# A change to a kernel

A Trainium2 kernel in raw Bass. Each change is traced through the code before it is run; then its result is given, and at the end why.

## The inputs

From the reference program:

~~~python
D_MODEL = 1024
BATCH = 1
SEQ = 256
DEPTH = 2
CTX_LEN = 256
GRID_W = 64
N_EVEN = (DEPTH + 1) // 2
N_ODD = DEPTH // 2
EPS = 1e-6
MLA_HEADS = 8
QK_NOPE = 64
QK_ROPE = 32
QK_HEAD = QK_NOPE + QK_ROPE
V_HEAD = 64
Q_LORA = 256
KV_LORA = 128
MLA_WIDTH = MLA_HEADS * V_HEAD
ROPE_BASE = 10000.0
ATTN_BLOCK = 128
S5_WIDTH = 512
S5_GROUP = 16
S5_GROUPS = S5_WIDTH // S5_GROUP
S5_STATE = 64
S5_MIN_STEP = 1e-3
S5_MAX_STEP = 1e-1
EVEN_IN = Q_LORA + KV_LORA + QK_ROPE + S5_WIDTH
EVEN_OUT = MLA_WIDTH + S5_WIDTH
HY_WIDTH = D_MODEL
FILT_EMB = 33
FILT_BANDS = (FILT_EMB - 1) // 2
FILT_HIDDEN = 64
SHORT_CONV = 3
HY_MIN_DECAY = -math.log(1e-2) / 1.5
HY_MAX_DECAY = -math.log(1e-2) / 0.3
N_EXPERTS = 64
TOP_K = 6
EXPERT_FF = 256
SHARED_FF = 256
ROUTE_SCALE = 2.5
MOE_BLOCK = 256
kernel_name = 'hybrid_mla_s5_hyena_moe_prefix_dit'
~~~

The reference program's inputs, by name, type and shape:

~~~text
x: float32 [1, 256, 1024]
c: float32 [1, 1024]
ctx: float32 [1, 256, 1024]
c_ctx: float32 [1024]
ada_w: float32 [2, 1024, 6144]
ada_b: float32 [2, 6144]
ev_w_in: float32 [1, 1024, 928]
mla_q_norm: float32 [1, 256]
mla_w_uq: float32 [1, 256, 768]
mla_kv_norm: float32 [1, 128]
mla_w_ukv: float32 [1, 128, 1024]
mla_q_qknorm: float32 [1, 96]
mla_k_qknorm: float32 [1, 96]
s5_lam_re: float32 [1, 2, 32, 64]
s5_lam_im: float32 [1, 2, 32, 64]
s5_log_step: float32 [1, 2, 32]
s5_b_re: float32 [1, 2, 32, 64, 16]
s5_b_im: float32 [1, 2, 32, 64, 16]
s5_c_re: float32 [1, 2, 32, 16, 64]
s5_c_im: float32 [1, 2, 32, 16, 64]
s5_d: float32 [1, 512]
s5_glu_w: float32 [1, 512, 512]
s5_glu_b: float32 [1, 512]
ev_w_out: float32 [1, 1024, 1024]
hy_w_in: float32 [1, 1024, 3072]
hy_conv_w: float32 [1, 3, 3072]
hy_conv_b: float32 [1, 3072]
hy_f_w1: float32 [1, 33, 64]
hy_f_b1: float32 [1, 64]
hy_f_w2: float32 [1, 64, 64]
hy_f_b2: float32 [1, 64]
hy_f_w3: float32 [1, 64, 2048]
hy_f_freq: float32 [1, 64]
hy_bias: float32 [1, 1024]
hy_w_out: float32 [1, 1024, 1024]
moe_router_w: float32 [2, 1024, 64]
moe_router_b: float32 [2, 64]
moe_w_gate: float32 [2, 64, 1024, 256]
moe_w_up: float32 [2, 64, 1024, 256]
moe_w_down: float32 [2, 64, 256, 1024]
moe_sh_gate: float32 [2, 1024, 256]
moe_sh_up: float32 [2, 1024, 256]
moe_sh_down: float32 [2, 256, 1024]
~~~

## The kernel

This version passes the check below. Parts that the changes do not touch are left out, as marked.

~~~python
import math
from contextlib import ExitStack
import numpy as np
import concourse.bass as bass
from concourse import mybir
F32 = mybir.dt.float32
U32 = mybir.dt.uint32
BF16 = mybir.dt.bfloat16
ALU = mybir.AluOpType
ACT = mybir.ActivationFunctionType
AX = mybir.AxisListType
P = 128
D = 1024
KD = D // P
L = 256
# ... lines 16 to 28 left out
NE, TOPK, FF = 64, 6, 256
ROUTE_SCALE = 2.5
HYW = 1024
FH, FE = 64, 33
# ... lines 33 to 43 stand in the diff
CTAB_STEPS = 24
DOWNS, SUMS = NG + 1, NG + 3
SPLIT = 3
SG = 4
NSETS = -(-NG // SG)
GU, HT, DN, ACC = 0, 1, 2, 4
# ... lines 50 to 52 left out
WEXP = KD * FF * 2 + (FF // P) * D
ADC = 512
NADC = 2 * 6 * D // ADC
# ... lines 56 to 69 left out
S5P, NS5P = offsets((("lre", NT5), ("lim", NT5), ("lst", NT5), ("br", NT5 * C5), ("bi", NT5 * C5),
                     ("cr", NT5 * C5), ("ci", NT5 * C5)))
CST, NCST = offsets((("ident", P), ("cos", L), ("sin", L), ("swap", QKH), ("eye16", C5), ("pick", 2 * HEADS - 1), ("fold", ROPE)))
# ... lines 73 to 86 stand in the diff
    def __call__(self, ins):
        self.n += 1
        ins.then_inc(self.own, 1)
        self.eng.wait_ge(self.own, self.n)
    def then(self, ins, name):
        self.counts[name] = self.counts.get(name, 0) + 1
        ins.then_inc(self.sem(name), 1)
        self.eng.wait_ge(self.sem(name), self.counts[name])
def program(nc, A):
    with ExitStack() as ctx:
        sems = {}
        def sem(name):
            if name not in sems:
                sems[name] = ctx.enter_context(nc.semaphore(name))
            return sems[name]
        NAR = 53200
        ar = ctx.enter_context(nc.sbuf_tensor("arena", [P, NAR], F32))
        ps = ctx.enter_context(nc.psum_tensor("ps", [P, 8, 512], F32))
# ... lines 105 to 130 left out
        hX = tiles(r_h, KD, L)
# ... lines 132 to 205 left out
        m2 = m1 + RING * WEXP
        wring = at(m1, RING * WEXP).rearrange("p (b n) -> p b n", b=RING)
# ... lines 208 to 216 left out
        sg, hh = at(m4 + L, FF), at(m4 + L + FF, FF)
        hT2 = tiles(m4 + L + 2 * FF, 2, P)
        r_mc = m4 + L + 2 * FF + 2 * P
# ... lines 220 to 222 left out
        selg = at(r_keep, 2 * SG * S).bitcast(BF16).rearrange("p (t g s) -> p t g s", t=2, g=SG)
        sel = at(r_sel, 4 * S).rearrange("p (b t s) -> p b t s", b=2, t=2)
        r_tab = r_sel + 4 * S
        pos = tiles(r_tab, 2, NE)
        rt = at(r_tab + 2 * NE, 4 * NE).rearrange("p (t e c) -> p t e c", t=2, c=2)
        wtab = at(r_tab + 6 * NE, NG)
# ... lines 229 to 232 left out
        order = at(r_tab + 8 * NE + 24, NE, 1).bitcast(U32)
        iota_last = at(r_tab + 9 * NE + 24, S)
        hot = [tiles(a, 2, P) for a in (r_sel, r_tab + 10 * NE + 24)]
        assert r_tab + 10 * NE + 24 + 2 * P <= rz
        def rt_at(i, n):
            base, first = (r_row, 0) if i < 16 else (r_keep + 8 * NE, 16) if i < 24 else (m2 + 2 * D, 24)
            return at(base + NE * (i - first), n)
# ... lines 240 to 242 left out
        NR = 4
        unsorted = rt_at(24, 2 * P).rearrange("p (k t) -> p k t", k=2)
        unsorted_t = rt_at(28, 2 * P).rearrange("p (k t) -> p k t", k=2)
        sorting = rt_at(32, P)
        loads, ahead = rt_at(34, NE), rt_at(35, NE)
        rank_at = rt_at(37, NE)
        own, rank, count, extent, crowded = (rt_at(0, NE)[:, i:i + 1] for i in range(5))
        oh_last = at(r_sel, L)
        rparts = rt_at(16, NE * NR).bitcast(BF16).rearrange("p (t e c) -> p t e c", t=2, c=NR)
        def mcst(name, i=0, n=None):
            a, w = MCST[name]
# ... lines 254 to 284 stand in the diff
            return ps[:, HT, a:a + 3 * NR * groups]
        def acc(k):
            return ps[:, ACC + k // 2, (k % 2) * L:(k % 2 + 1) * L]
        def most_tokens(li, eng):
            return eng.value_load(flags[:, li:li + 1], min_val=0, max_val=L + HALF)
# ... lines 290 to 317 left out
        HC = {"fc": h3 + 16384, "fs": h3 + 16640, "zemb": h3 + 17408, "ic": m2 + 4096, "is": m2 + 4608, "decay": m1}
# ... lines 319 to 332 left out
        def scol(li, j, k, m=0):
# ... lines 334 to 338 left out
        def near(i):
            return i - sum(j < i for j in FAR)
        def far_half(i, half):
            return tiles(FAR[i] + half * 4 * ADC, 4, ADC)
        def ada_chunk(pe, i):
            c, first, last_one = (i - FIRST, FIRST, LATER - 1) if i < LATER else (i - LATER, LATER + 1, NADC - 1)
# ... lines 345 to 351 left out
            if i in FAR:
                pe.wait_ge(sem("far_in"), 16 * (sum(j < i for j in FAR) + 1))
            for half in range(2):
                if i not in FAR:
                    pe.wait_ge(sem(f"ada_in{half}"), 16 * (near(i) - FIRST + 1))
                for k in range(4):
                    a = 2 * (GROUP - 1 - c)
                    w = far_half(i, half) if i in FAR else ada_half(i, half)
                    last = pe.matmul(ps[32 * k:32 * k + 2 * GROUP, 7, :], scz[:, 4 * half + k, a:a + 2 * GROUP], w[:, k],
                                     start=i == first and half == 0, stop=i == last_one and half == 1, skip_group_check=True)
# ... lines 362 to 393 left out
        def _(sp):
            def load(dst, src, name, n=16):
                sp.dma_start(dst, src).then_inc(sem(name), 16)
# ... lines 397 to 440 left out
            load(w_att[1], A["ev_w_out"][:, 1:4], "wout_in")
            ada_load(LATER - 1)
            sp.wait_ge(sem("pv_mm"), HEADS // 2)
# ... lines 444 to 452 stand in the diff
                load(at(r_mc, NMCST), A["mcst"], "rw_in")
            def moe_loads(li):
# ... lines 455 to 512 stand in the diff
                    load(hyw[:, 0], A["hy_w_in"][HYP[0]], "hyw_in0")
                sp.wait_ge(sem("dn_mm"), (li + 1) * DOWNS)
                sp.wait_ge(sem("hscr_out"), 16 * (li + 1))
                def more(s, i):
                    sp.wait_ge(sem(f"ov_d{li}"), i * OVD + OVD * NE * (s - 1) + 1)
                    e = sp.value_load(order[0:1, bass.ds(i, 1)], min_val=0, max_val=NE - 1)
# ... lines 519 to 525 stand in the diff
            sp.wait_ge(sem("att_mm"), 1)
            first_experts(0, (2,))
# ... lines 528 to 543 left out
            for name in ("ic", "is"):
# ... lines 545 to 557 left out
                ada_load((LATER + 4, LATER + 6, NADC - 1)[n - 3])
            sp.wait_ge(sem("hy_proj"), 4)
# ... lines 560 to 566 stand in the diff
            sp.wait_ge(sem("conv_mm"), KD)
            router_loads(1)
            sp.wait_ge(sem("conv_done"), 6)
            first_experts(1, (0,))
# ... lines 571 to 576 left out
        def _(pool):
# ... lines 578 to 587 left out
            ch.then(pool.tensor_copy(kh[NOPE:QKH], krl[NOPE:QKH].unsqueeze(1).broadcast_to([ROPE, HEADS, 2 * L])), "kr_copied")
# ... lines 589 to 600 left out
            a8, b8 = (v.unsqueeze(1).broadcast_to([P, XCH // 2, 2, NT5]) for v in (A8, B8))
# ... lines 602 to 604 left out
            for out in (est[:, 0:8], tree[:, 0:4], est[:, 0:2], st[:, 2:3]):
                n //= 2
                w1, w2 = wide[:, 0:n], wide[:, 8:8 + n]
                step(out, a.unsqueeze(1).broadcast_to([P, n, 2, NT5]), b.unsqueeze(1).broadcast_to([P, n, 2, NT5]),
# ... lines 609 to 619 left out
            def moe_pool(li):
# ... lines 621 to 625 left out
                pool.wait_ge(sem("tables_ready"), TABLES * (li + 1))
# ... lines 627 to 637 left out
        def _(pe):
            def mm(out, lhsT, rhs, start, stop, skip=False):
                return pe.matmul(out, lhsT, rhs, start=start, stop=stop, skip_group_check=skip)
            def idle_products(bank, n):
                for _ in range(n):
# ... lines 643 to 647 left out
            def token_norms(first, bank, use):
                for k in range(KD):
                    pe.wait_ge(sem("squared"), first + k + 1)
# ... lines 651 to 654 left out
            def spread_roots(bank, use):
                pe.wait_ge(sem("rr_ready"), use + 1)
                for t in range(2):
                    last = mm(ps[:, bank, L + t * P:L + (t + 1) * P], rr[:, t:t + 1].broadcast_to([P, P]), ident, True, True)
                last.then_inc(sem("norm_mm"), 1)
            def chunk_kernels(half):
# ... lines 661 to 666 left out
                for i in range(2):
                    for d in range(2):
                        j0 = 0 if d == 0 else 1
                        off = (2 * i + d) * TW
                        for b, tab in ((bdr, ctr), (bdi, ctn)):
# ... lines 672 to 857 left out
            def s5_outputs(p):
# ... lines 859 to 864 left out
                for d in range(2):
                    j0 = 1 - d
                    for r, tab in ((0, ctr), (1, ctn)):
                        for i in range(4):
                            for g in pair:
                                rows, gp = slice((g % 2) * N5, (g % 2 + 1) * N5), (8 * i + g) // 2
                                states = st[rows, 2:2 + XCH, r, 2 * gp] if d == 0 else stb[rows, :, r, gp]
                                last = mm(out_of(i, g), states, tab[rows, gp, d, j0:j0 + T5].rearrange("p j c -> p (j c)"), False, d == 1 and r == 1)
# ... lines 873 to 928 left out
            def moe_pe(li):
                def turn(out, in_, one, first):
                    return mm(out, in_, one, True, True) if first else pe.transpose(out, in_, one)
                def gate_up_of(n):
                    for k in range(KD):
                        if n == NG - 1 and k == KD // 2:
                            pe.wait_ge(sem("w_back"), 16 * 3 * (li + 1))
                        for c, rows in column_tiles(n):
                            last = mm(ps[rows, GU, :], xgT[n % 2][:, k, rows], gate_up(slot_of(c), k), k == 0, k == KD - 1)
# ... lines 938 to 940 left out
                def down_of(n, halves=range(2)):
                    for half in halves:
# ... lines 943 to 946 left out
                def pick_rows(n):
                    pe.wait_ge(sem("hot_ready"), li * NG + n + 1)
                    for k in range(KD):
                        for t in range(2):
                            last = mm(ps[:, DN + k // 4, (k % 4) * P:(k % 4 + 1) * P], rows_of[:, t, k * P:(k + 1) * P], hot[n % 2][:, t], t == 0, t == 1)
                    last.then_inc(sem("picked_mm"), 1)
                def to_tokens(n, ks):
                    for k in ks:
# ... lines 955 to 957 left out
                def last_to_tokens(ks):
                    for k in ks:
# ... lines 960 to 963 left out
                for k in range(KD):
                    pe.wait_ge(sem("hx_ready"), 2 * KD * li + k + 1)
                    last = mm(ps[NE * (k % 2):NE * (k % 2 + 1), 5, 0:L], rw[:, k], hX[:, k], k < 2, k >= KD - 2, skip=True)
                last.then_inc(sem("logits"), 1)
                def rows_turned(n):
                    t, c = n // 2, n % 2
                    for k in range(4):
                        last = pe.transpose(ps[:, n, k * P:(k + 1) * P], hX[:, 4 * c + k, t * P:(t + 1) * P], ident)
# ... lines 972 to 974 left out
                for t in range(2):
                    last = mm(ps[:, 5, L + t * NE:L + (t + 1) * NE], lt[:, t * P:(t + 1) * P], folded, True, True)
# ... lines 977 to 986 stand in the diff
                    for n in range(SG * q, min(SG * (q + 1), NG)):
                        c, m = columns_of(n)[0][0], len(columns_of(n))
                        for t in range(2):
                            last = mm(table_of(n)[:, 0:NR * m], selg[:, t, n % SG], rparts[:, t, c:c + m].rearrange("p e c -> p (e c)"), t == 0, t == 1, skip=True)
                    last.then_inc(sem("tab_mm"), 1)
                def shared_down(k):
                    for f in range(2):
                        last = mm(acc(k), w_down(SHARED, f, k // 4)[:, (k % 4) * P:(k % 4 + 1) * P], hTs[:, f], k == 0 and f == 0, False, skip=True)
                    return last
                shared_gate_up(0)
# ... lines 997 to 999 left out
                mm(ps[:, 0, 0:NE], mcst("tri"), m0, True, True)
                mm(ps[:, 0, NE:2 * NE], ones, m0, True, False)
                mm(ps[:, 0, NE:2 * NE], mcst("tri"), m1_, False, True)
                mm(ps[:, 0, 2 * NE:3 * NE], ones, m0, True, False)
                mm(ps[:, 0, 2 * NE:3 * NE], ones, m1_, False, True).then_inc(sem("route_mm"), 1)
                shared_gate_up(1, range(0, 4))
                pe.wait_ge(sem("route"), 4 * li + 2)
                for t in range(2):
                    last = pe.transpose(ps[:, 3, t * P:(t + 1) * P], unsorted[:, t], ident)
# ... lines 1009 to 1042 stand in the diff
                    if n >= 1:
                        pe.wait_ge(sem("h_done"), li * NG + n)
                    gate_up_of(n).then_inc(sem("gu_mm"), 1)
# ... lines 1046 to 1057 left out
                    if n < NSETS:
                        pe.wait_ge(sem("tables_ready"), TABLES * li + 2 + n)
# ... lines 1060 to 1070 left out
                    if t >= 0 and not whole(t):
                        pe.wait_ge(sem(f"w_dn{t % 2}"), 16 * down_loads(t, li))
                    if n == NG - 1:
                        down_of(n, (0,)).then_inc(sem("dn_mm"), 1)
                        down_of(n, (1,)).then_inc(sem("dn_mm"), 1)
                        break
                    down_of(n).then_inc(sem("dn_mm"), 1)
# ... lines 1078 to 1087 left out
                def more(s, i):
# ... lines 1089 to 1100 left out
                    for k in range(KD):
                        last = mm(ps[0:S, GU, :], xgT[0][:, k, 0:S], gate_up(0, k), k == 0, k == KD - 1)
# ... lines 1103 to 1123 left out
            def project(n, js=range(4)):
# ... lines 1125 to 1128 left out
                for m in range(js[0] * KD, (js[-1] + 1) * KD):
# ... lines 1130 to 1136 left out
                    last = mm(ps[:, 2 * (1 - n % 2) + j // 2, (j % 2) * L:(j % 2 + 1) * L], hyw[:, n % 3, k, j * P:(j + 1) * P], hX[:, k], k == 0 and j % 2 == 0, k == KD - 1, skip=True)
# ... lines 1138 to 1141 left out
            def halves(banks, mat, src, c, name):
# ... lines 1143 to 1235 left out
        def _(act):
# ... lines 1237 to 1370 left out
            def shifted(li, use, jsh):
                for k in range(KD):
                    act.wait_ge(sem("hx_scaled"), KD * use + k + 1)
                    f(hX[:, k], hX[:, k], ACT.Identity, bias=scol(li, jsh, k)).then_inc(sem("hx_ready"), 1)
            def moe_act(li):
# ... lines 1376 to 1389 left out
                act.wait_ge(sem("sh_gu"), 2 * li + 1)
                f(sgs, ps[:, 6, :], ACT.Silu).then_inc(sem("sh_sg"), 1)
                def picked_rows(n):
                    act.wait_ge(sem("picked_mm"), li * NG + n + 1)
                    f(xgT[n % 2][:, 0:4].rearrange("p k t -> p (k t)"), ps[:, DN, :], ACT.Copy).then_inc(sem("xt_act"), 1)
                picked_rows(0)
                for n in range(NG):
                    if n + 1 < NG and picked_ahead(n + 1):
                        picked_rows(n + 1)
                    act.wait_ge(sem("gu_mm"), li * NG + n + 1)
                    if n >= 1:
                        act.wait_ge(sem("h_done"), li * NG + n)
                    f(sg, ps[:, GU, 0:FF], ACT.Silu).then_inc(sem("sg_ready"), 1)
                    if n + 1 < NG and not picked_ahead(n + 1):
                        picked_rows(n + 1)
                    act.wait_ge(sem("dn_mm"), li * DOWNS + n + (1 if n < NG - 1 else 2))
# ... lines 1406 to 1412 left out
                def more(s, i):
                    act.wait_ge(sem(f"ov_p{li}"), i * OVP + OVP * NE * (s - 1) + 3)
                    f(sg[0:S], ps[0:S, GU, 0:FF], ACT.Silu).then_inc(sem(f"ov_a{li}"), 1)
# ... lines 1416 to 1466 left out
        def _(dve):
            ch = Chain(dve, sem("dve_chain"), sem)
            tt, ts, stt = dve.tensor_tensor, dve.tensor_scalar, dve.scalar_tensor_tensor
# ... lines 1470 to 1476 left out
            dve.tensor_reduce(cst("fold"), ident.rearrange("p (g m) -> p m g", m=ROPE), AX.X, ALU.add).then_inc(sem("cleared"), 1)
# ... lines 1478 to 1527 left out
            def normed(li, use, bank, jsh):
# ... lines 1529 to 1533 left out
                for k in range(KD):
                    stt(hX[:, k], xT[:, k], scol(li, jsh + 1, k), ps[:, bank, L:2 * L], M, M).then_inc(sem("hx_scaled"), 1)
            for k in range(KD):
                ts(hT[:, k, 0:L], hT[:, k, 0:L], scol(0, 1, k, 1), scol(0, 0, k, 1), M, AD).then_inc(sem("h_ctx"), 1)
# ... lines 1538 to 1575 left out
            def chunk_table(i):
                part, step = i // 6, i % 6
# ... lines 1578 to 1612 left out
            ch(tt(td, col("s5d", 0, GP, 32).rearrange("p (i q) -> p i q", q=4).unsqueeze(3).broadcast_to([32, 4, 4, C5]),
                  cst("eye16", 32).unsqueeze(1).unsqueeze(1).broadcast_to([32, 4, 4, C5]), M))
# ... lines 1615 to 1618 left out
            for half in range(2):
                dve.wait_ge(sem("kk_mm"), half + 1)
                src = ps[:, (0, 3)[half], :].rearrange("p (i d j c) -> p i d j c", d=2, j=T5, c=C5)
                gs = slice(2 * half, 2 * half + 2)
# ... lines 1623 to 1633 left out
            def rope(first, v):
                for b in range(4):
                    dve.wait_ge(sem("rot_mm"), first + b + 1)
                    ch.then(tt(turn_tmp[:, 2 * b:2 * b + 2], ps[0:QKH, turning[b], :].rearrange("p (h t) -> p h t", h=2),
                               cst("sin", QKH).unsqueeze(1).broadcast_to([QKH, 2, L]), M), "rope_done")
                ch(tt(v, v, cst("cos", QKH).unsqueeze(1).broadcast_to([QKH, HEADS, L]), M))
# ... lines 1640 to 1645 left out
            def pair_step(out, state, flipped, add, n):
                t1, t2 = wide[:, 0:n], out
                a, b = (v.unsqueeze(1).broadcast_to([P, n, 2, NT5]) for v in (A8, B8))
# ... lines 1649 to 1652 left out
            for n in range(2 * HEADS + 1):
                if n < 2 * HEADS:
                    dve.wait_ge(sem("scores_done"), n + 1)
                    ch(dve.tensor_reduce(at(r_st + 32, 1), ps[:, score_bank[n % 3], :], AX.X, ALU.max))
                    ch.then(ts(at(r_st + n, 1), at(r_st + 32, 1), -QKH ** -0.5, None, M), "max_done")
                if n >= 1:
# ... lines 1659 to 1661 left out
                    ch.then(ts(prob[:, k % 3], prob[:, k % 3], at(r_st + 33, 1), None, M), "prob_ready")
                if n in (2, 4):
                    half = slice((n - 2) * 4, (n - 2) * 4 + 8)
                    even, odd = est[:, XCH:NCH:2][:, half], est[:, XCH + 1:NCH:2][:, half]
                    flipped = est[:, XCH:NCH:2, ::-1][:, half]
                    a, b = (v.unsqueeze(1).broadcast_to([P, 8, 2, NT5]) for v in (A8, B8))
# ... lines 1668 to 1689 left out
            for li, j in ((0, 4), (1, 1)):
                ch(ts(mod[:, li, j], mod[:, li, j], 1.0, None, AD))
# ... lines 1692 to 1694 left out
            def moe_dve(li):
                normed(li, 2 * li, (4, 0)[li], 3)
# ... lines 1697 to 1705 stand in the diff
                dve.wait_ge(sem("rexp"), li + 1)
                ch(dve.memset(sorting, 0.0))
                def T(i, n=1):
                    return rt_at(i, NE * n)
                ch(ts(T(2, 2), T(2, 2), 1.0, None, AD))
# ... lines 1711 to 1713 left out
                def over_experts(v):
                    return v.unsqueeze(2).broadcast_to([P, 2, NE])
# ... lines 1716 to 1718 left out
                ch(tt(b_, s_, T(0).unsqueeze(1).broadcast_to([P, 2, NE]), AD))
# ... lines 1720 to 1722 left out
                ch(tt(eq, b_, over_experts(top[:, :, TOPK - 1]), ALU.is_equal))
                ch(dve.tensor_reduce(need, gt, AX.X, AD))
                ch(ts(need, need, -1.0, float(TOPK), M, AD))
# ... lines 1726 to 1730 left out
                ch(tt(w_, gt, s_, M))
                ch(dve.tensor_reduce(need, w_, AX.X, AD))
# ... lines 1733 to 1744 stand in the diff
                ch(dve.tensor_reduce(rank, ahead, AX.X, AD))
                for h in range(2):
# ... lines 1747 to 1770 stand in the diff
                          of_groups[:, :, :, 0].unsqueeze(3).broadcast_to([P, 2, n, S]), ALU.is_equal))
                    for t in range(2):
                        ins = tt(selg[:, t, g:g + n, S:].rearrange("p g (h s) -> p g h s", h=2), mcst("iota", 0, HALF).unsqueeze(1).unsqueeze(1).broadcast_to([P, n, 2, HALF]),
                                 of_groups[:, t, :, 1:3].unsqueeze(3).broadcast_to([P, n, 2, HALF]), ALU.is_equal)
                        ch(ins) if t == 0 else ch.then(ins, "sel_ready")
                def tables(q):
                    a, b = SG * q, min(SG * (q + 1), NG)
                    dve.wait_ge(sem("tab_mm"), NSETS * li + q + 1)
                    tab = table_of(a, b - a).rearrange("p (g c) -> p g c", c=3 * NR)
# ... lines 1780 to 1820 stand in the diff
                    ch(tt(small[:, t], small[:, t], shift[:, t], AD))
                def rest_of_rows(n):
                    dve.wait_ge(sem("y_act"), 2 * (li * NG + n) + 2)
                    tt(yb[:, 2], yr, yb[:, 1], SU).then_inc(sem("y_dve"), 1)
                for n in range(NG):
                    if n >= 1:
                        rest_of_rows(n - 1)
                    if n + 1 < NG and picked_ahead(n + 1):
                        picked_rows(n + 1)
                    if n >= 2:
                        dve.wait_ge(sem("sc_mm"), li * SUMS + n - 1)
                    ts(oh[:, n % 2] if n < NG - 1 else oh_last, mcst("iota", 0, L), tokf[:, n:n + 1], None, ALU.is_equal).then_inc(sem("oh_ready"), 1)
# ... lines 1833 to 1835 left out
                    stt(hh, sg, wtab[:, n:n + 1], ps[:, GU, FF:2 * FF], M, M).then_inc(sem("h_done"), 1)
                    if n + 1 < NG and not picked_ahead(n + 1):
                        picked_rows(n + 1)
                    if n + 2 < NG:
                        hot_columns(n + 2)
                    dve.wait_ge(sem("ht_mm"), li * NG + n + 1)
                    if n >= 1:
                        dve.wait_ge(sem("dn_mm"), li * DOWNS + n)
                    dve.tensor_copy(hT2.rearrange("p f t -> p (f t)"), ps[:, HT, 0:2 * P]).then_inc(sem("hT_ready"), 1)
                    if n == NG - 1:
                        dve.wait_ge(sem("dn_mm"), li * DOWNS + n + 1)
                        dve.tensor_copy(yr[:, 0:512], ps[:, DN, :]).then_inc(sem("y_dve"), 2)
                        break
                    dve.wait_ge(sem("dn_mm"), li * DOWNS + n + 1)
# ... lines 1850 to 1859 left out
                def more(s, i):
# ... lines 1861 to 1867 left out
                    oc(one_hot(sel[:, 0], iota_last if s == L // S else mcst("iota_more", (s - 1) * S, S), i))
                    oc(dve.tensor_copy(sel[:, 1, :, 0:2], rt[:, :, bass.ds(i, 1)].rearrange("p t e c -> p t (e c)")))
                    dve.wait_ge(ovp, i * OVP + OVP * base + 1)
                    found = ps[0:S, HT, 0:2]
                    oc(ts(ov[:, 1:2], found[:, 0:1], 0.0, mcst("beyond")[0:S], ALU.is_equal, M))
                    oc(tt(ov[:, 1:2], ov[:, 1:2], found[:, 0:1], AD))
                    oc(ts(ib[:, 0:1], ov[:, 1:2], -1.0, None, AD))
                    oc(dve.tensor_copy(ov[:, 0:1], found[:, 1:2]))
                    oc(ts(ov[:, 3:4], found[:, 0:1], -1.0, None, AD))
                    oc(dve.memset(ov[:, 2:3], 0.0))
                    oc(ts(ov_oh, mcst("iota", 0, L)[0:S], ov[:, 3:4], None, ALU.is_equal))
# ... lines 1879 to 1882 left out
                    oc(stt(hh[0:S], sg[0:S], ov[:, 0:1], ps[0:S, GU, FF:2 * FF], M, M))
# ... lines 1884 to 1894 left out
            def filter_argument(i):
# ... lines 1896 to 1899 left out
                ch(ts(a, ps[0:FH, 4 + i, 0:L], col("fb1" if i == 0 else "fb2", rows=FH), col("freq", rows=FH), AD, M))
                reduced(at(hsc, L, FH), a, t, 0)
                ch.then(ts(t, t, 0.0, None, M), "hid_arg")
# ... lines 1903 to 1914 left out
            def filter_ends(w):
                for c in range(2):
                    half = slice(c * 512, (c + 1) * 512)
# ... lines 1918 to 2016 left out
def columns(v):
# ... lines 2018 to 2041 left out
def hyena_constants():
# ... lines 2043 to 2048 left out
    C, S = np.cos(w).astype(np.float32), np.sin(w).astype(np.float32)
# ... lines 2050 to 2052 left out
    put("is", tiles_of(np.ascontiguousarray(S.T) / np.float32(L)))
# ... lines 2054 to 2127 left out
    A = {k[3:]: nc.dram_tensor(k, v.shape, mybir.dt.from_np(v.dtype), kind="ExternalInput").ap() for k, v in arrays.items()}
# ... lines 2129 to 2133 left out
~~~

## The check

Each version is built for the chip and then run in the instruction-level simulator with its race detector on. The run must end, and the outputs must be finite and agree with the reference within bounds. A version can fail by a data race, a semaphore race, a deadlock, NaN or inf, wrong values, a read of memory that it has not written, or a refusal by the build. The simulator fills memory that was never written with NaN and refuses most reads of bytes that still belong to an earlier tile.

## Change 1, to the kernel above

~~~diff
--- before.py
+++ after.py
@@ -33,11 +33,12 @@
 RING, FIRST_SLOT, SHARED = 6, 3, 2
 S, HALF = 64, 32
 STATIC = 4
-FIXED = STATIC + 1
-PAIRS = STATIC // 2
-NG = PAIRS + (NE - STATIC) // 3
-BIG = STATIC + NG - PAIRS
-TRIPLES = NG - PAIRS
+FIXED_COLUMNS = (0, 1, 2, 5)
+TRIPLES = (NE - 4) // 3
+NG = TRIPLES + 2
+LAST = TRIPLES
+MIDDLE = 12
+BIG = TRIPLES + 4
 LATE = 8
 FIRST, GROUP = 4, 12
 SECOND, FILL_AT, LATER = 9, 11, 16
@@ -73,14 +74,24 @@
 MCST, NMCST = offsets((("tri", P), ("iota", S), ("iota_more", L - S), ("tok", 2), ("row", 2), ("beyond", 1)))
 HCST, NHCST = offsets((("fc", 2 * L), ("fs", 2 * L), ("ic", 2 * L), ("is", 2 * L), ("decay", 2 * HYW), ("zemb", L)))
 def columns_of(n):
-    if n < PAIRS:
-        return [(2 * n, slice(0, S)), (2 * n + 1, slice(S, 2 * S))]
-    c = STATIC + 3 * (n - PAIRS)
+    if n in (0, MIDDLE):
+        c = 0 if n == 0 else NE - 2
+        return [(c, slice(0, S)), (c + 1, slice(S, 2 * S))]
+    c = 2 + 3 * (n - 1 - (n > MIDDLE))
     return [(c, slice(0, S)), (c + 1, slice(S, S + HALF)), (c + 2, slice(S + HALF, 2 * S))]
 def column_tiles(n):
     return [(c, slice(a, a + HALF)) for c, rows in columns_of(n) for a in range(rows.start, rows.stop, HALF)]
-def group_of(c):
-    return c // 2 if c < STATIC else PAIRS + (c - STATIC) // 3
+def slots_of(n):
+    if n in (0, MIDDLE):
+        return (FIRST_SLOT, FIRST_SLOT + 1) if n == 0 else (0, FIRST_SLOT)
+    if n < MIDDLE:
+        return (0, 3, 4) if n % 2 == 0 else (5, 1, SHARED)
+    return (0, 3, 1) if n % 2 == 0 else (5, 4, SHARED)
+SLOT, GROUP_OF, FREED_BY = {}, {}, {}
+for n in range(NG):
+    for slot, (c, _) in zip(slots_of(n), columns_of(n)):
+        FREED_BY[c] = max((GROUP_OF[b] for b in SLOT if SLOT[b] == slot), default=None)
+        SLOT[c], GROUP_OF[c] = slot, n
 class Chain:
     def __init__(self, eng, semaphore, sem):
         self.eng, self.own, self.sem, self.n, self.counts = eng, semaphore, sem, 0, {}
@@ -254,31 +265,34 @@
             return at(r_mc + a + i, w if n is None else n)
         def gate_up(slot, k):
             return wring[:, slot, k * 2 * FF:(k + 1) * 2 * FF]
+        def shared_quarter(c, k):
+            at_k = (c // 2) * KD * FF + k * FF + (c % 2) * P
+            return wring[:, SHARED, at_k:at_k + P]
         def w_down(slot, f, c):
             a = 2 * KD * FF + f * D + c * 512
             return wring[:, slot, a:a + 512]
         def down_aside(c):
-            return c % RING == SHARED + RING - FIRST_SLOT and c < 2 * RING
+            return c in (4, 4 + RING)
         def w_down_of(c, f, half):
             a = r_h + f * D + half * 512
             return at(a, 512) if down_aside(c) else w_down(slot_of(c), f, half)
-        def slot_of(e):
-            return (e + FIRST_SLOT) % RING
+        def slot_of(c):
+            return SLOT[c]
         def whole(t):
-            return LATE <= t < TRIPLES - 2
+            return LATE <= t < LAST
         def picked_ahead(n):
-            return LATE < n - PAIRS < TRIPLES - 1
+            return LATE < n - 1 < LAST
         def split_gate_up(c):
-            return RING <= c < STATIC + 9
+            return c == 4 or RING <= c < 14
         def down_loads(t, li):
             def loads(last):
-                return sum(0 if whole(i) else 2 if i == 0 else 3 for i in range(t % 2, last + 1, 2))
-            return li * loads(TRIPLES - 1) + loads(t)
+                return sum(0 if whole(i) else 2 if i < 2 else 3 for i in range(t % 2, last + 1, 2))
+            return li * loads(LAST - t % 2) + loads(t)
         def triple_loads(t, li):
             def loads(last):
                 return sum(2 if split_gate_up(c) else 1 for i in range(t % 2, last + 1, 2)
-                           for c in range(STATIC + 3 * i, STATIC + 3 * i + 3) if c >= FIXED)
-            return li * loads(TRIPLES - 1) + loads(t)
+                           for c, _ in columns_of(i + 1) if c not in FIXED_COLUMNS)
+            return li * loads(LAST - t % 2) + loads(t)
         TABLES = 1 + NSETS
         def table_of(n, groups=1):
             a = L + 3 * NR * (n % SG)
@@ -444,9 +458,14 @@
             sp.wait_ge(sem("wout_in"), 32)
             load(glu_w, A["glu_w"], "wout_in")
             load(w_s5, A["ev_w_out"][:, 4:], "wout_in")
+            def shared_load(li):
+                halves = A["w_shared"][li][:, 0:2 * KD * FF].rearrange("p (k h n) -> p h k n", k=KD, h=2)
+                for h in range(2):
+                    load(wring[:, SHARED, h * KD * FF:(h + 1) * KD * FF].rearrange("p (k n) -> p k n", n=FF), halves[:, h], "w_shared")
+                load(wring[:, SHARED, 2 * KD * FF:], A["w_shared"][li][:, 2 * KD * FF:], "w_shared")
             def first_experts(li, experts):
                 for e in experts:
-                    load(wring[:, slot_of(e)], A["w_experts"][li, e], f"w_pair{min(e // 2, 1)}")
+                    load(wring[:, slot_of(FIXED_COLUMNS[e])], A["w_experts"][li, e], f"w_pair{e // 2}")
             def router_loads(li):
                 load(rw, A["router_w"][li], "rw_in")
                 load(rt_at(0, NE), A["router_b"][li:li + 1].broadcast_to([P, NE]), "rw_in")
@@ -455,58 +474,53 @@
                 sp.wait_ge(sem("x_mixed"), KD * (li + 1))
                 if li == 0:
                     router_loads(0)
-                first_experts(li, (3, 4))
+                first_experts(li, (3,))
                 def expert_at(c):
                     return sp.value_load(order[0:1, c:c + 1], min_val=0, max_val=NE - 1)
                 GUW = 2 * KD * FF
                 FRONT = GUW // 2
                 def gate_up_part(columns, experts, t, front):
                     for c in columns:
-                        n = group_of(c - RING)
+                        n = FREED_BY[c]
                         if front and n < SPLIT:
                             sp.wait_ge(sem("gu_front"), li * SPLIT + n + 1)
                         else:
                             sp.wait_ge(sem("gu_mm"), li * NG + n + 1)
                         part = slice(0, FRONT) if front else slice(FRONT, GUW)
-                        name = "w_back" if t == TRIPLES - 1 and not front else f"w_gu{t % 2}"
+                        name = "w_back" if t == LAST and not front else f"w_gu{t % 2}"
                         load(wring[:, slot_of(c), part], A["w_experts"][li, experts[c]][:, part], name)
                 def half_loads(columns, experts, t, down):
                     part, name = (slice(GUW, WEXP), f"w_dn{t % 2}") if down else (slice(0, GUW), f"w_gu{t % 2}")
                     for c in columns:
-                        if c - RING >= 0:
-                            sp.wait_ge(sem("dn_mm" if down else "gu_mm"), li * (DOWNS if down else NG) + group_of(c - RING) + 1)
-                        else:
-                            sp.wait_ge(sem("sh_gu"), 2 * (li + 1))
-                        if down and down_aside(c - RING) and not down_aside(c):
+                        if FREED_BY[c] is not None:
+                            sp.wait_ge(sem("dn_mm" if down else "gu_mm"), li * (DOWNS if down else NG) + FREED_BY[c] + 1)
+                        if down and c == 4 + 2 * RING:
                             sp.wait_ge(sem("sh_down"), li + 1)
                         load(at(r_h, 2 * D) if down and down_aside(c) else wring[:, slot_of(c), part], A["w_experts"][li, experts[c]][:, part], name)
                 sp.wait_ge(sem("tables_ready"), TABLES * li + 1)
-                first = {c: expert_at(c) for c in range(FIXED, STATIC + 6)}
-                half_loads((5,), first, 0, False)
-                half_loads((5,), first, 0, True)
-                for front in (True, False):
-                    gate_up_part((6,), first, 0, front)
-                    gate_up_part((7,), first, 1, front)
-                half_loads((6,), first, 0, True)
-                half_loads((7,), first, 1, True)
-                gate_up_part((8, 9), first, 1, True)
-                gate_up_part((8, 9), first, 1, False)
-                half_loads((8, 9), first, 1, True)
-                for t in range(2, NG - PAIRS):
-                    triple = range(STATIC + 3 * t, STATIC + 3 * t + 3)
-                    experts = {c: expert_at(c) for c in triple}
-                    if t in (2, TRIPLES - 1):
-                        gate_up_part(triple, experts, t, True)
-                        gate_up_part(triple, experts, t, False)
-                        half_loads(triple, experts, t, True)
+                first = {3: expert_at(3)}
+                half_loads((3,), first, 0, False)
+                first[4] = expert_at(4)
+                half_loads((3,), first, 0, True)
+                for n, part in enumerate((slice(0, FRONT), slice(FRONT, GUW))):
+                    sp.wait_ge(sem("sh_gu"), 2 * li + n + 1)
+                    load(wring[:, SHARED, part], A["w_experts"][li, first[4]][:, part], "w_gu0")
+                half_loads((4,), first, 0, True)
+                for t in range(1, LAST + 1):
+                    columns = [c for c, _ in columns_of(t + 1) if c not in FIXED_COLUMNS]
+                    experts = {c: expert_at(c) for c in columns}
+                    if t in (1, 2, 3, LAST):
+                        gate_up_part(columns, experts, t, True)
+                        gate_up_part(columns, experts, t, False)
+                        half_loads(columns, experts, t, True)
                         continue
                     if whole(t):
-                        for c in triple:
-                            sp.wait_ge(sem("dn_mm"), li * DOWNS + group_of(c - RING) + 1)
+                        for c in columns:
+                            sp.wait_ge(sem("dn_mm"), li * DOWNS + FREED_BY[c] + 1)
                             load(wring[:, slot_of(c)], A["w_experts"][li, experts[c]], f"w_gu{t % 2}")
                         continue
-                    half_loads(triple, experts, t, False)
-                    half_loads(triple, experts, t, True)
+                    half_loads(columns, experts, t, False)
+                    half_loads(columns, experts, t, True)
                 if li == 0:
                     sp.wait_ge(sem("hscr_out"), 16)
                     sp.wait_ge(sem("dn_mm"), NG - 1)
@@ -519,7 +533,7 @@
                     sp.dma_start(wring[:, 0], A["w_experts"][li, e]).then_inc(sem(f"ov_w{li}"), 16)
                 overflow(sp, more, most_tokens(li, sp))
             sp.wait_ge(sem("y_mm"), 1)
-            load(wring[:, SHARED], A["w_shared"][0], "w_shared")
+            shared_load(0)
             first_experts(0, (0,))
             sp.wait_ge(sem("ada_mm"), LATER)
             first_experts(0, (1,))
@@ -560,7 +574,7 @@
             sp.wait_ge(sem("hf_ready"), 8)
             load(hyo, A["hy_w_out"], "hyo_in")
             sp.wait_ge(sem("hy_proj"), 6)
-            load(wring[:, SHARED], A["w_shared"][1], "w_shared")
+            shared_load(1)
             sp.wait_ge(sem("filter_mm"), 14 + 1)
             sp.wait_ge(sem("Y_ready"), 2)
             first_experts(1, (1, 2))
@@ -977,10 +991,10 @@
                 last.then_inc(sem("logits"), 1)
                 for n in range(1, 4):
                     rows_turned(n)
-                pe.wait_ge(sem("w_shared"), 16 * (li + 1))
+                pe.wait_ge(sem("w_shared"), 48 * (li + 1))
                 def shared_gate_up(c, ks=range(KD)):
                     for k in ks:
-                        last = mm(ps[:, 6 + c // 2, (c % 2) * L:(c % 2 + 1) * L], gate_up(SHARED, k)[:, c * P:(c + 1) * P], hX[:, k], k == 0, k == KD - 1)
+                        last = mm(ps[:, 6 + c // 2, (c % 2) * L:(c % 2 + 1) * L], shared_quarter(c, k), hX[:, k], k == 0, k == KD - 1)
                     return last
                 def find_tokens(q):
                     pe.wait_ge(sem("sel_ready"), li * NSETS + q + 1)
@@ -1009,34 +1023,35 @@
                 last.then_inc(sem("hrow_mm"), 1)
                 shared_gate_up(1, range(4, KD)).then_inc(sem("sh_gu"), 1)
                 pe.wait_ge(sem("route"), 4 * li + 3)
-                mm(ps[0:1, 2, 2 * P:2 * P + NE], mcst("tok", 0, 1), sorting[:, 0:NE], True, True)
+                mm(ps[0:1, GU, 0:NE], mcst("tok", 0, 1), sorting[:, 0:NE], True, True).then_inc(sem("route_mm"), 1)
                 pe.wait_ge(sem("route_copied"), 6 * (li + 1))
                 for t in range(2):
                     last = mm(ps[:, 2, t * P:(t + 1) * P], unsorted_t[:, t], sorting, True, True)
                 last.then_inc(sem("route_mm"), 1)
+                shared_gate_up(2)
                 pe.wait_ge(sem("route"), 4 * (li + 1))
                 mm(ps[0:1, 0, 3 * NE:4 * NE], extent, ident[:, 0:NE], True, True).then_inc(sem("route_mm"), 1)
-                shared_gate_up(2)
                 pick_rows(0)
+                shared_gate_up(3, range(0, 4))
+                shared_gate_up(3, range(4, KD)).then_inc(sem("sh_gu"), 1)
                 find_tokens(0)
-                shared_gate_up(3).then_inc(sem("sh_gu"), 1)
                 def filler(n, ks):
                     return to_tokens(n - 1, ks)
                 def shared_part(n, last):
-                    ks = ((0,), (1,)) if n == 0 else ((2, 3), (4,)) if n == 3 else ((5, 6), (7,)) if n == 4 else ((), ())
+                    ks = ((0,), (1,)) if n == 0 else ((2, 3), (4,)) if n == 2 else ((5, 6), (7,)) if n == 3 else ((), ())
                     for k in ks[last]:
                         ins = shared_down(k)
                         if k == KD - 1:
                             ins.then_inc(sem("sh_down"), 1)
                 for n in range(NG):
-                    t = n - PAIRS
+                    t = n - 1
                     if n + 1 < NG and picked_ahead(n + 1):
                         pe.wait_ge(sem("y_act"), 2 * (li * NG + n) - 1)
                         pe.wait_ge(sem("y_dve"), 2 * (li * NG + n) - 1)
                         pick_rows(n + 1)
-                    if t < 0:
-                        pe.wait_ge(sem(f"w_pair{n}"), 16 * (2, 3)[n] * (li + 1))
-                    else:
+                    if n < 2:
+                        pe.wait_ge(sem(f"w_pair{n}"), 16 * 2 * (li + 1))
+                    if n >= 1:
                         pe.wait_ge(sem(f"w_gu{t % 2}"), 16 * triple_loads(t, li))
                     pe.wait_ge(sem("xt_act"), li * NG + n + 1)
                     pe.wait_ge(sem("xt_dve"), li * NG + n + 1)
@@ -1697,9 +1712,10 @@
                 dve.wait_ge(sem("rw_in"), 48 * (li + 1))
                 ch(dve.tensor_copy(rt[:, :, :, 0], mcst("tok").unsqueeze(2).broadcast_to([P, 2, NE])))
                 ch(dve.tensor_copy(rparts[:, :, :, 0], mcst("tok").unsqueeze(2).broadcast_to([P, 2, NE])))
-                ch(dve.tensor_copy(rank_at[:, 0:STATIC], mcst("iota", 0, STATIC)))
-                placed = rank_at[:, STATIC:].rearrange("p (g m) -> p g m", m=3)
-                ch(dve.tensor_copy(placed[:, :, 0], mcst("iota", STATIC, BIG - STATIC)))
+                ch(dve.tensor_copy(rank_at[:, 0:2], mcst("iota", 0, 2)))
+                ch(dve.tensor_copy(rank_at[:, NE - 2:], mcst("iota", BIG - 2, 2)))
+                placed = rank_at[:, 2:NE - 2].rearrange("p (g m) -> p g m", m=3)
+                ch(dve.tensor_copy(placed[:, :, 0], mcst("iota", 2, TRIPLES)))
                 for m in range(2):
                     ch(dve.tensor_copy(placed[:, :, 1 + m], mcst("iota", BIG, NE - BIG).rearrange("p (g m) -> p g m", m=2)[:, :, m]))
                 ch(ts(iota_last, mcst("iota_more", 2 * S, S), float(S), None, AD))
@@ -1733,12 +1749,12 @@
                 ch(dve.reciprocal(need, need))
                 ch(ts(need, need, ROUTE_SCALE, None, M))
                 ch(tt(unsorted[:, :, NE:], w_, over_experts(need), M))
-                dve.wait_ge(sem("route_mm"), 3 * li + 1)
+                dve.wait_ge(sem("route_mm"), 4 * li + 1)
                 ch(stt(unsorted[:, :, 0:NE], ps[:, 0, 0:2 * NE].rearrange("p (t e) -> p t e", t=2), 1.0, gt, AD, M))
                 ch.then(ts(unsorted[:, :, 0:NE], unsorted[:, :, 0:NE], -1.0, None, AD), "route")
                 counts = ps[:, 0, 2 * NE:3 * NE]
                 ch(stt(loads, counts, float(NE), mcst("iota"), M, SU))
-                ch(ts(loads[:, 0:FIXED], mcst("iota", 0, FIXED), -1.0, 1e6, M, AD))
+                ch(ts(loads[:, 0:STATIC], mcst("iota", 0, STATIC), -1.0, 1e6, M, AD))
                 ch(tt(ahead, loads, folded, M))
                 ch(dve.tensor_reduce(own, ahead, AX.X, AD))
                 ch(ts(ahead, loads, own, None, ALU.is_gt))
@@ -1747,24 +1763,38 @@
                     rows = slice(h * NE, (h + 1) * NE)
                     ins = ts(sorting[rows, h * NE:(h + 1) * NE], rank_at[rows], rank[rows], None, ALU.is_equal)
                     ch(ins) if h == 0 else ch.then(ins, "route")
+                def hot_columns(n):
+                    if n in (0, MIDDLE):
+                        slots = unsorted[:, :, 0:2] if n == 0 else pos[:, :, NE - 2:]
+                        tt(hot[n % 2].rearrange("p t (h s) -> p t h s", h=2), mcst("iota").unsqueeze(1).unsqueeze(1).broadcast_to([P, 2, 2, S]),
+                           slots.unsqueeze(3).broadcast_to([P, 2, 2, S]), ALU.is_equal).then_inc(sem("hot_ready"), 1)
+                        return
+                    c = columns_of(n)[0][0]
+                    ch(tt(hot[n % 2][:, :, 0:S], mcst("iota").unsqueeze(1).broadcast_to([P, 2, S]), pos[:, :, c:c + 1].broadcast_to([P, 2, S]), ALU.is_equal))
+                    tt(hot[n % 2][:, :, S:].rearrange("p t (h s) -> p t h s", h=2), mcst("iota", 0, HALF).unsqueeze(1).unsqueeze(1).broadcast_to([P, 2, 2, HALF]),
+                       pos[:, :, c + 1:c + 3].unsqueeze(3).broadcast_to([P, 2, 2, HALF]), ALU.is_equal).then_inc(sem("hot_ready"), 1)
+                hot_columns(0)
+                dve.wait_ge(sem("route_mm"), 4 * li + 2)
+                ch.then(ts(order, ps[0:1, GU, 0:NE], -1.0, None, AD), "tables_ready")
+                dve.wait_ge(sem("route_mm"), 4 * li + 3)
+                by_rank = ps[:, 2, 0:2 * P].rearrange("p (t n) -> p t n", t=2)
+                ch(dve.tensor_copy(pos, by_rank[:, :, 0:NE]))
+                ch(dve.tensor_copy(rt[:, :, :, 1], by_rank[:, :, NE:]))
                 ch(tt(ahead, counts, folded, M))
                 ch(dve.tensor_reduce(count, ahead, AX.X, AD))
                 ch(ts(extent, rank, float(BIG), float(HALF), ALU.is_ge, M))
                 ch(ts(crowded, count, float(HALF), None, ALU.is_gt))
                 ch(tt(extent, extent, crowded, M))
                 ch.then(tt(extent, extent, count, AD), "route")
-                dve.wait_ge(sem("route_mm"), 3 * li + 2)
-                ch.then(ts(order, ps[0:1, 2, 2 * P:2 * P + NE], -1.0, None, AD), "tables_ready")
-                by_rank = ps[:, 2, 0:2 * P].rearrange("p (t n) -> p t n", t=2)
-                ch(dve.tensor_copy(pos, by_rank[:, :, 0:NE]))
-                ch(dve.tensor_copy(rt[:, :, :, 1], by_rank[:, :, NE:]))
                 def one_hot(out, slots, e):
                     return tt(out, slots.unsqueeze(1).broadcast_to([P, 2, S]), pos[:, :, bass.ds(e, 1)].broadcast_to([P, 2, S]), ALU.is_equal)
                 def one_hots(q):
-                    a, b = max(SG * q, PAIRS), min(SG * (q + 1), NG)
-                    if q == 0:
-                        ch(tt(selg[:, :, 0:PAIRS].rearrange("p t g (h s) -> p t (g h) s", h=2), mcst("iota").unsqueeze(1).unsqueeze(1).broadcast_to([P, 2, STATIC, S]),
-                              pos[:, :, 0:STATIC].unsqueeze(3).broadcast_to([P, 2, STATIC, S]), ALU.is_equal))
+                    a, b = SG * q, min(SG * (q + 1), NG)
+                    if a in (0, MIDDLE):
+                        c, g = columns_of(a)[0][0], a % SG
+                        ch(tt(selg[:, :, g].rearrange("p t (h s) -> p t h s", h=2), mcst("iota").unsqueeze(1).unsqueeze(1).broadcast_to([P, 2, 2, S]),
+                              pos[:, :, c:c + 2].unsqueeze(3).broadcast_to([P, 2, 2, S]), ALU.is_equal))
+                        a += 1
                     c, n, g = columns_of(a)[0][0], b - a, a % SG
                     of_groups = pos[:, :, c:c + 3 * n].rearrange("p t (g m) -> p t g m", m=3)
                     ch(tt(selg[:, :, g:g + n, 0:S], mcst("iota").unsqueeze(1).unsqueeze(1).broadcast_to([P, 2, n, S]),
@@ -1780,41 +1810,32 @@
                     ch(ts(tokf[:, a:b], tab[:, :, 0], -1.0, None, AD))
                     ch(dve.tensor_reduce(wtab[0:S, a:b], tab[0:S, :, 1:NR], AX.X, AD))
                     ch(dve.tensor_reduce(wtab[S:S + HALF, a:b], tab[S:S + HALF, :, NR + 1:2 * NR], AX.X, AD))
-                    if a < PAIRS:
-                        ch(dve.tensor_reduce(wtab[S + HALF:, a:PAIRS], tab[S + HALF:, 0:PAIRS - a, NR + 1:2 * NR], AX.X, AD))
-                    t = max(a, PAIRS)
+                    t = a
+                    if a in (0, MIDDLE):
+                        ch(dve.tensor_reduce(wtab[S + HALF:, a:a + 1], tab[S + HALF:, 0:1, NR + 1:2 * NR], AX.X, AD))
+                        t = a + 1
                     ch.then(dve.tensor_reduce(wtab[S + HALF:, t:b], tab[S + HALF:, t - a:, 2 * NR + 1:3 * NR], AX.X, AD), "tables_ready")
-                def hot_columns(n):
-                    c = columns_of(n)[0][0]
-                    if n < PAIRS:
-                        tt(hot[n % 2].rearrange("p t (h s) -> p t h s", h=2), mcst("iota").unsqueeze(1).unsqueeze(1).broadcast_to([P, 2, 2, S]),
-                           pos[:, :, c:c + 2].unsqueeze(3).broadcast_to([P, 2, 2, S]), ALU.is_equal).then_inc(sem("hot_ready"), 1)
-                        return
-                    ch(tt(hot[n % 2][:, :, 0:S], mcst("iota").unsqueeze(1).broadcast_to([P, 2, S]), pos[:, :, c:c + 1].broadcast_to([P, 2, S]), ALU.is_equal))
-                    tt(hot[n % 2][:, :, S:].rearrange("p t (h s) -> p t h s", h=2), mcst("iota", 0, HALF).unsqueeze(1).unsqueeze(1).broadcast_to([P, 2, 2, HALF]),
-                       pos[:, :, c + 1:c + 3].unsqueeze(3).broadcast_to([P, 2, 2, HALF]), ALU.is_equal).then_inc(sem("hot_ready"), 1)
                 def picked_rows(n):
                     dve.wait_ge(sem("picked_mm"), li * NG + n + 1)
                     dve.tensor_copy(xgT[n % 2][:, 4:8].rearrange("p k t -> p (k t)"), ps[:, DN + 1, :]).then_inc(sem("xt_dve"), 1)
-                hot_columns(0)
                 rest = T(21, 2).rearrange("p (t e) -> p t e", t=2)
                 ch(dve.tensor_copy(rparts[:, :, :, 1], rt[:, :, :, 1]))
                 ch(tt(rest, rt[:, :, :, 1], rparts[:, :, :, 1], SU))
                 ch(dve.tensor_copy(rparts[:, :, :, 2], rest))
                 ch(tt(rest, rest, rparts[:, :, :, 2], SU))
                 ch(dve.tensor_copy(rparts[:, :, :, 3], rest))
-                dve.wait_ge(sem("route_mm"), 3 * (li + 1))
+                picked_rows(0)
+                dve.wait_ge(sem("route_mm"), 4 * (li + 1))
                 ch(dve.tensor_reduce(need[0:1, 0:1], ps[0:1, 0, 3 * NE:4 * NE], AX.X, ALU.max))
                 ch(dve.tensor_copy(flags[:, li:li + 1], need[0:1, 0:1]))
                 one_hots(0)
                 hot_columns(1)
-                picked_rows(0)
                 tables(0)
                 one_hots(1)
                 dve.wait_ge(sem("sh_gu"), 2 * li + 2)
                 dve.wait_ge(sem("sh_sg"), li + 1)
                 tt(hTs.rearrange("p f t -> p (f t)"), sgs, ps[:, 7, :], M).then_inc(sem("sh_hidden"), 1)
-                small = pos[:, :, STATIC:].rearrange("p t (g m) -> p t g m", m=3)[:, :, :, 1:3]
+                small = pos[:, :, 2:NE - 2].rearrange("p t (g m) -> p t g m", m=3)[:, :, :, 1:3]
                 shift = rt_at(2, 4 * (NE - BIG) // 2).rearrange("p (t g m) -> p t g m", t=2, m=2)
                 for t in range(2):
                     ch(ts(shift[:, t], small[:, t], float(HALF), float(HALF), ALU.is_ge, M))
~~~

### Trace

**Step 1: hunks in order.**
- Constants: FIXED_COLUMNS, TRIPLES=20, NG=22, LAST=20, MIDDLE=12, BIG=24 (NG and BIG keep their values).
- columns_of, slots_of, SLOT/GROUP_OF/FREED_BY: a new column order and ring slots.
- shared_quarter, down_aside, whole, picked_ahead, split_gate_up and the load counts: rewritten.
- shared_load: three DMAs on `w_shared`; experts 0 to 3 on `w_pair0/1`.
- moe_loads: new order on SP; column 4 goes into SHARED after `sh_gu`.
- PE: `w_shared` 48; the order product moves from bank 2 to bank GU (0) with its own `route_mm`; shared quarters reordered; shared_part at n=2,3; new weight waits.
- DVE: rank_at layout; `route_mm` four per layer; hot_columns(0) from `unsorted`; order, pos and extent reordered; one_hots, tables, picked_rows(0) and small changed.

**Step 2: columns and ranks.** Group 0 has columns 0,1; group 1 has 2..4; group 11 has 32..34; group 12 has 62,63; group 13 has 35..37; group 21 has 59..61. All 64 columns appear once. rank_at gives 0,1 to columns 0,1; 2..21 to the triples' first columns; 22,23 to columns 62,63; and 24..63 to the 40 small ones. `loads[:, 0:STATIC]` forces experts 0..3 to ranks 0..3, so they land in columns 0,1,2,5, which is FIXED_COLUMNS. The layouts agree.

**Step 3: slots.** Group 0: 3,4. Group 1: 5,1,2. Group 2: 0,3,4. Group 3: 5,1,2. Group 12: 0,3. Group 13: 5,4,2. Group 14: 0,3,1. Group 21: 5,4,2. FREED_BY: columns 2,3,4 and 5 None; 6,7 group 0; 8..10 group 1; 11..13 group 2; 62,63 group 10; 35 group 11; 36 group 10; 40 group 11; 59..61 group 19. Each names the latest earlier user of its slot. first_experts places 0..3 in 3,4,5,0, the same slots as before.

**Step 4: do load counts match the waits?**
- t=0: SP issues column 3 once and column 4 twice on `w_gu0`; triple_loads(0)=1+2=3; downs 2.
- t=1: columns 6,7 in two parts each, 4; downs 2, as `2 if i < 2`.
- t=2 and t=3: 6 each, with columns 8..13 all split; downs 3.
- t=4: column 14 onward is unsplit, 3 and 3.
- t=11 is whole: two loads, and the sum over columns_of(12) gives 2.
- t=20: fronts 3 on `w_gu0`, backs 3 on `w_back` (PE waits 16*3*(li+1)), downs 3.
- `w_pair0` and `w_pair1` each have 32, and PE waits 16*2. Column 5's expert 3 is covered by the wait at n=1.

The layer multiplier uses loads(LAST - t%2), 20 or 19, each parity's last index. No count is off.

**Step 5: can a later load fill an earlier wait on a shared semaphore?** Loads for t+2 first wait on group t+1, the very group that waited for t. Odd case t=12: column 36 is freed by group 10, but 35 is issued first and waits for group 11. At t=13, column 38 waits for group 12 before 40. t=2's first load waits on `gu_front` of group 1, whose PE wait is already met. SP's program order closes it.

**Step 6: shared weights.** The source is split `(k h n) -> h k n` with n=256; shared_quarter reads (c//2)*2048 + k*256 + (c%2)*128, the old block k*512 + c*128. Quarters 0,1 thus sit in words 0..2047, which equals FRONT. The first column-4 part waits `sh_gu` 2*li+1 (quarters 0,1 finished), the second 2*li+2. MATMULs complete in program order, as the Trainium skill states under TensorE, so one increment on the last product is enough.

**Step 7: column 4's down weights overwrite hX at r_h.** FREED_BY[4] is None, so half_loads itself waits for nothing. SP had already waited `sh_gu` 2*li+2, after quarter 3, the last printed reader of hX on PE. Column 10 reuses r_h after `dn_mm` of group 1. Column 16's down goes over the shared down weights and waits `sh_down`, raised in group 3, whose own loads (t=2) are issued earlier. No cycle.

**Step 8: order product in bank 0.** `mm(ps[0:1, GU, 0:NE], ...)` follows `route` 4*li+3, by which time DVE has read the positions and `loads`. But `counts` in the same bank is read again afterwards. Its `start` clears bits, not data (the Trainium skill, PSUM), and columns 128..191 are not written. Collision? DVE sits at `route_mm` 4*li+2, then 4*li+3, before that read, and PE's next write to bank 0 waits `route` 4*(li+1), raised after it. Ordered.

**Step 9: bank 2.** pick_rows(0) writes banks 2 and 3. `pos` and `rt` are copied from bank 2 before the extent's `route`, which PE awaits before pick_rows(0). Ordered; the copies were moved ahead for this.

**Step 10: picked_rows(0) now precedes the extent read.** `xt_dve` can therefore be raised while DVE has yet to read `ps[0:1, 0, 3 * NE:4 * NE]`, and gate_up_of(0) writes that bank. Does anything else hold PE? find_tokens(0) precedes the loop and waits `sel_ready`, raised by one_hots(0), which is after the chained read. Closed by that wait. For deadlock: picked_mm needs hot_ready and `route` 4, both given earlier by DVE, so neither side is stuck.

**Step 11: hot_columns(0) from `unsorted`.** Experts 0,1 are columns 0,1, so the positions are identical, and the write of `unsorted` was chained. hot[0] at r_sel is written earlier than before; whether `folded` or `lt` share r_sel is in left-out lines. The printed aliases of r_sel (sel, oh_last) are used later.

**Step 12: tables.** q=0 and q=3 treat their first group as a pair: 8 table columns are written, and the S+HALF rows read NR+1:2*NR of `0:1`; triples start at t-a=1. The unwritten columns 8..11 are not read. `small` is pos 2..61, 20 triples, and shift 80 words as before. one_hots(3) takes c=35, n=3, g=1. Fine.

**Step 13: shared_part at n=2,3.** Only k=0 starts a bank here, so banks 5..7 must be started by something else; to_tokens' flags are left out. The filler at n=1 is to_tokens(0, ...), which is before n=2, so the shift by one group need not alter that order.

**Step 14: the last slots.** After `dn_mm` NG-1, hyw[:,0] is loaded while group 21 still uses slots 5,4,2 (formerly 4,5,0). hyw's address is left out. Slot 1 stays free in both versions. Slot 2 is newly busy. Swapping 1 for 4 after MIDDLE fits hyw[:,0] in slot 1, but no printed line shows it.

**Step 15: weighing.** No printed fault is found. Unseen waits on `route_mm` or `w_shared` and the place of hyw are the residual risks. The riskiest new access is the late extent read in bank 0 after picked_rows(0), closed by `pe.wait_ge(sem("sel_ready"), li * NSETS + q + 1)`. The forecast is that it passes.

Verdict before the run: it passes the check (chance of passing: 84 in 100).

### Result

The version passed the check. It also gave the right result on a Trainium2 chip.

## Why change 1 passed

A near version failed with a semaphore race:

~~~text
SemaphoreRace: PE (I-5800) waits for semaphore $132 w_gu0 >= 336, which can be met by SP (I-804) (incremented it to 304), SP (I-810) (incremented it to 320), SP (I-816) (incremented it to 336) and also by SP (I-810) (incremented it to 320), SP (I-816) (incremented it to 336), SP (I-879) (incremented it to 352): on hardware the wait may pass after either.
~~~

From that version to this one:

~~~diff
--- before.py
+++ after.py
@@ -87,5 +87,5 @@
     if n < MIDDLE:
         return (0, 3, 4) if n % 2 == 0 else (5, 1, SHARED)
-    return (0, 3, 1) if n % 2 == 0 else (4, 5, SHARED)
+    return (0, 3, 1) if n % 2 == 0 else (5, 4, SHARED)
 SLOT, GROUP_OF, FREED_BY = {}, {}, {}
 for n in range(NG):
~~~

The near version broke at the shared count `w_gu0`. In layer 0, `triple_loads(10, 0)` is 3 + 6 + 4·3 = 21, so group 11 waits for 336. The next load on that semaphore is the first of t=12, column 35.

`whole(12)` holds, so SP first waits `dn_mm` for `FREED_BY[c] + 1`. With `(5, 4, SHARED)`, column 35 takes slot 5, freed by group 11. PE raises that `dn_mm` after group 11's 336 wait, so no increment of t=12 can help to meet it. Column 36, whose slot 4 was freed by group 10, stands behind it in SP's program order.

In the near version, `(4, 5, SHARED)` gave column 35 slot 4, freed by group 10. Group 10's `dn_mm` precedes group 11's wait, so that load could run beside t=10's three. The message shows this: SP's I-804, I-810 and I-816 reach 304, 320 and 336; I-879 reaches 352, the 22nd increment of 16, which by the count above is column 35's load. Any three of the four meet 336.

The message states the rule. The Trainium skill's DMA page agrees: with two DMAs in flight on one semaphore, a wait can pass before the earlier has fully landed.

The trace in hindsight. The forecast was right. Step 5 decided it: "column 36 is freed by group 10, but 35 is issued first and waits for group 11" is exactly the order that the near version lacked. Step 3's slots and step 4's counts, recounted, support it.

Step 11 (what shares r_sel), step 13 (who starts banks 5 to 7) and step 14 (the address of `hyw[:,0]`) rested on left-out lines. The simulator pass shows no fault there in the runs made, without showing the lines themselves. The chip result adds that the values came out right.

To carry over. When ring slots are reassigned while loads of alternate groups share one DMA semaphore, check that the first load issued for a group waits on something raised after the previous wait on that semaphore, or after the loads that this wait counts have landed. The order of slots within a group can decide it.
